# A change to a kernel

A Trainium2 kernel in raw Bass. Each change is traced through the code before it is run; then its result is given, and at the end why.

## The inputs

From the reference program:

~~~python
D_MODEL = 1024
BATCH = 1
SEQ = 512
DEPTH = 2
HEAD_DIM = 64
N_GROUP_HEADS = 4
GROUP_WIDTH = N_GROUP_HEADS * HEAD_DIM
MIX_WIDTH = 4 * GROUP_WIDTH
MLA_Q_RANK = 256
MLA_KV_RANK = 128
MLA_NOPE = 64
MLA_ROPE = 32
MLA_V = 64
SWA_KV_HEADS = 2
SWA_WINDOW = 128
IDX_HEADS = 8
IDX_DIM = 32
DSA_TOPK = 256
FOX_HEADS = 4
D_FF = 4 * D_MODEL
ROPE_THETA = 10000.0
Q_BLOCK = 128
EPS = 1e-6
IN_SPLITS = (
    MLA_Q_RANK, MLA_KV_RANK, MLA_ROPE,
    GROUP_WIDTH, SWA_KV_HEADS * HEAD_DIM, SWA_KV_HEADS * HEAD_DIM,
    GROUP_WIDTH, GROUP_WIDTH, GROUP_WIDTH, IDX_HEADS * IDX_DIM, IDX_DIM, IDX_HEADS,
    GROUP_WIDTH, GROUP_WIDTH, GROUP_WIDTH, FOX_HEADS,
)
IN_WIDTH = sum(IN_SPLITS)
DEPTH_2 = 1
HEADS_PER_GROUP = 8
ATTN_GROUPS = ((128, 1), (512, 4), (2048, 16))
N_GROUPS = len(ATTN_GROUPS)
N_ATTN_HEADS = N_GROUPS * HEADS_PER_GROUP
ATTN_WIDTH = HEADS_PER_GROUP * HEAD_DIM
QKV_WIDTH = N_GROUPS * 3 * ATTN_WIDTH
BLOCK = 128
POOL_WINDOWS = (2, 4, 8, 16)
def setup_inputs(seed=0):
    out = dict(first_inputs(seed))
    for name, value in second_inputs(seed + 1).items():
        if name != "x":
            out[name + "_2"] = value
    return out
def setup_inputs(seed=0):
    import zlib
    import numpy as np
    out = dict(_drawn_inputs(seed))
    spreads = {}
    factors = {'mla_q_norm': 8.0,
     'mla_kv_norm': 6.039,
     'swa_sinks': 8.0,
     'fox_b_f': 2.867,
     'norm_g_2': 3.683,
     'b_ada_2': 8.0,
     'pool_scale_2': 3.308}
    for name, (base, spread) in spreads.items():
        noise = np.random.default_rng([zlib.crc32(name.encode()), seed]).standard_normal(out[name].shape)
        drawn = base * np.exp(spread * noise) if base else spread * noise
        out[name] = __import__('jax').numpy.asarray(drawn.astype(out[name].dtype))
    for name, factor in factors.items():
        out[name] = (out[name] * factor).astype(out[name].dtype)
    return out
~~~

## The kernel

This version passes the check below. Parts that the changes do not touch are left out, as marked.

~~~python
from contextlib import ExitStack
import math
import numpy as np
import concourse.bass as bass
from concourse import mybir
F32 = mybir.dt.float32
F32R = mybir.dt.float32r
BF16 = mybir.dt.bfloat16
ALU = mybir.AluOpType
ACT = mybir.ActivationFunctionType
AX = mybir.AxisListType
P = 128
D_MODEL = 1024
SEQ = 512
DEPTH = 2
TT = SEQ // P
KT = D_MODEL // P
D_FF = 4 * D_MODEL
EPS = 1e-6
TOP_K = 128
HEADS = 4
HD = 64
MLA_ROPE = 32
MLA_QK = 96
ROUNDS = TOP_K // 8
FOX_K = HD + 2
NEG = -1e30
# ... lines 28 to 38 left out
HALF_K = KT // 2
RAW_SLOTS = 4
SPLIT_SLOTS = 2
# ... lines 42 to 45 left out
FFN_JOB = OUT_JOB + 2
FFN_GROUPS = 4
# ... lines 48 to 64 left out
    at, pt = qk_units(0), {}
# ... lines 66 to 79 left out
SM_EXP = 0
LAYER_SM = SM_EXP + 2 * TT
# ... lines 82 to 85 left out
    half = dim // 2
# ... lines 87 to 93 left out
    before = np.where(j > i, 0.0, NEG)
# ... lines 95 to 99 left out
B2_H = 8
B2_HEADS = B2_H * len(B2_WINDOW)
STRIDE = 4
NUM_BUCKETS = 32
SKEW = 3 * P
# ... lines 105 to 109 left out
COL_Z = 3 * 3 * D_ATTN
COL_U = COL_Z + D_ATTN
# ... lines 112 to 128 stand in the diff
assert TOTAL_PIECES % RAW_SLOTS == 0
def unit2(job):
    return UNIT0 + TT * job + TT * max(0, job - BRANCH if job < OUT2 else 2)
def piece2(job):
    return PIECE0 + 2 * job
# ... lines 134 to 136 left out
    return [(g, m, 2 * a, 2, 2 if m else 1) for m in range(TT) for a in range(2)]
# ... lines 138 to 145 stand in the diff
    hot = np.zeros((NUM_BUCKETS + 1, 3, SKEW), np.float32)
    for g, (win, dil) in enumerate(B2_WINDOW):
        step = dil if g < 2 else STRIDE
# ... lines 149 to 168 left out
FIRST_GROUP_PIECE = 2 * FFN_JOB
# ... lines 170 to 176 left out
UNITS_CREDIT, PAIR_CREDIT, IDX_CREDIT = TT, 2, 4
class Steps:
    def __init__(self, eng, sem):
        self.eng, self.sem, self.n = eng, sem, 0
    def done(self, ins):
        self.n += 1
        ins.then_inc(self.sem, 1)
        self.eng.wait_ge(self.sem, self.n)
# ... lines 185 to 187 left out
class Room:
    def __init__(self, nc, at):
        self.nc, self.at = nc, at
    def place(self, name, shape, dt=F32):
        t = self.nc.alloc_sbuf_tensor_at(name, shape, dt, offset=self.at)
        self.at += -(-(2 if dt == BF16 else 4) * math.prod(shape[1:]) // 32) * 32
        return t
def build(nc, A, out):
    ctx = ExitStack()
    with ctx:
        def sem(name):
            return ctx.enter_context(nc.semaphore(name))
        c_rope64 = nc.inline_tensor(rope_tables(HD), "rope64_table")
        c_rope32 = nc.inline_tensor(rope_tables(MLA_ROPE), "rope32_table")
        c_mask = nc.inline_tensor(mask_tables(), "mask_table")
# ... lines 203 to 208 stand in the diff
        raw = base.place("raw", [P, RAW_SLOTS, HALF_K, 512])
        w_hi = base.place("w_hi", [P, SPLIT_SLOTS, HALF_K, 512], F32R)
        w_lo = base.place("w_lo", [P, SPLIT_SLOTS, HALF_K, 512], F32R)
        masks = base.place("masks", [P, 5 * P])
        window, causal, upto = masks[:, 0:2 * P], masks[:, P:2 * P], masks[:, 2 * P:3 * P]
        ones, ident = masks[:, 3 * P:4 * P], masks[:, 4 * P:5 * P]
# ... lines 215 to 219 left out
        sumsq, var, std = (base.place(n, [P, TT]) for n in ("sumsq", "var", "std"))
        rstd, newton, inv_square = (base.place(n, [P, TT]) for n in ("rstd", "newton", "inv_square"))
# ... lines 222 to 227 stand in the diff
        hT_at = base.at
        room = Room(nc, hT_at)
        h_hi, h_lo = room.place("h_hi", [P, KT, SEQ], F32R), room.place("h_lo", [P, KT, SEQ], F32R)
        free_at = room.at
        room = Room(nc, hT_at)
# ... lines 233 to 236 left out
        room = Room(nc, free_at)
# ... lines 238 to 241 left out
        early = Room(nc, room.at)
        cqT, ckvT = early.place("cqT", [P, 2, SEQ]), early.place("ckvT", [P, SEQ])
        rows_v = room.place("rows_v", [P, TT, 512])
# ... lines 245 to 251 stand in the diff
        qiT, kiT = room.place("qiT", [P, 2, SEQ]), room.place("kiT", [P, SEQ])
# ... lines 253 to 260 left out
        room = Room(nc, xn_at)
# ... lines 262 to 280 stand in the diff
        sum_a, sum_b = room.place("sum_a", [P, TT, PACK]), room.place("sum_b", [P, TT, PACK])
        last_at = max(last_at, room.at)
        room = Room(nc, stage_at)
        at_hi, at_lo = room.place("at_hi", [P, 4, SEQ], F32R), room.place("at_lo", [P, 4, SEQ], F32R)
        pt_hi, pt_lo = room.place("pt_hi", [P, 4, SEQ], F32R), room.place("pt_lo", [P, 4, SEQ], F32R)
# ... lines 286 to 297 stand in the diff
        best, part_a, part_b = (room.place(n, [P, TT, B2_H]) for n in ("best", "part_a", "part_b"))
        G = ctx.enter_context(nc.psum_tensor("G", [P, 4, 512], F32))
        S = ctx.enter_context(nc.psum_tensor("S", [P, 4, 512], F32))
# ... lines 301 to 304 left out
        high_ready, low_ready = sem("high_ready"), sem("low_ready")
        pieces_asked = sem("pieces_asked")
        half_used = sem("half_used")
        bank_filled, bank_drained = sem("bank_filled"), sem("bank_drained")
        tr_filled, tr_drained = sem("tr_filled"), sem("tr_drained")
# ... lines 310 to 312 left out
        small_filled, small_drained = sem("small_filled"), sem("small_drained")
# ... lines 314 to 316 left out
        sumsq_ready, var_ready, std_ready, xn_ready, rstd_ready = (
# ... lines 318 to 321 left out
        mix_split = sem("mix_split")
        idx_rows_ready, gate_abs_ready, gate_exp_ready, log_f_ready = (
            sem(n) for n in ("idx_rows_ready", "gate_abs_ready", "gate_exp_ready", "log_f_ready"))
# ... lines 325 to 333 stand in the diff
        combine_max, combine_exp = sem("combine_max"), sem("combine_exp")
        pack_ready, pack_saved, pack_loaded = sem("pack_ready"), sem("pack_saved"), sem("pack_loaded")
        z_rows_ready, sigma_ready, pooled_ready = sem("z_rows_ready"), sem("sigma_ready"), sem("pooled_ready")
# ... lines 337 to 345 stand in the diff
                c0 = {Z_JOB: COL_Z, U_JOB: COL_U, ZP_JOB: COL_ZP, GATE_JOBS: COL_GA, GATE_JOBS + 1: COL_GA + 512,
                      GATE_JOBS + 2: COL_GP, GATE_JOBS + 3: COL_GP + 512}[job]
                w, k0 = A["w_in_2"], half * HALF_K
            elif job < OUT2:
                w, c0, k0 = A["w_pool_br_2"] if half else A["w_attn_br_2"], 512 * (job - BRANCH), 0
            else:
                w, c0, k0 = A["w_out_2"], 512 * (job - OUT2), half * HALF_K
            return w[0, k0 * P:(k0 + HALF_K) * P, c0:c0 + 512].rearrange("(k p) n -> p k n", p=P)
# ... lines 354 to 365 stand in the diff
                (gate_row[:], A["b_ada_2"][0:1, 2 * D_MODEL:3 * D_MODEL].broadcast_to([P, D_MODEL])),
                (pool_gain[:], column(A["pool_scale_2"][0, :])),
# ... lines 368 to 391 stand in the diff
                    sp.wait_ge(pack_saved, 16)
                    sp.dma_start(sum_b[:], merge_dram.rearrange("(t p) c -> p t c", p=P)).then_inc(pack_loaded, 16)
                if job == ZP_JOB:
                    sp.wait_ge(z_rows_ready, 1)
                    sp.dma_start(pool_w[:], A["pool_w_2"][0].rearrange("g c e -> c g e")).then_inc(pool_w_loaded, 16)
            for t in range(TT):
                sp.wait_ge(out_ready, t + 1)
                sp.dma_start(out[0, P * t:P * t + P, :], X[:, t, :]).then_inc(out_saved, 16)
            sp.wait_ge(out_saved, 16 * TT)
# ... lines 401 to 404 left out
        def second_scalar(act, split_high, square_sums, square_roots):
            def ahead(job, half):
                c = 2 * (job + 1) + half
                s = c % RAW_SLOTS
                act.wait_ge(raw_loaded[s], DEPTH * LAYER_LOADS[s] + 16 * (c // RAW_SLOTS + 1))
                if half:
                    act.wait_ge(bank_filled, unit2(job + 1))
                elif BRANCH <= job < OUT2:
                    act.wait_ge(bank_filled, unit2(job) + TT)
                else:
                    act.wait_ge(half_used, DEPTH * LAYER_JOBS + job + 1 - (2 if job >= OUT2 else 0))
                act.activation(w_hi[:, c % SPLIT_SLOTS], raw[:, c % RAW_SLOTS], ACT.Copy).then_inc(high_ready, 1)
            def columns_out(job, place, func=ACT.Copy, scale=1.0):
# ... lines 418 to 442 stand in the diff
                if k >= 2:
                    act.wait_ge(tr_drained, TR2_NORM + k - 1 + PAIR_CREDIT)
                act.activation(h_full[:, k % 2, :], S[:, k % 4, :], ACT.Identity, scale=mod[:, KT + k:KT + k + 1],
                               bias=mod[:, k:k + 1]).then_inc(full_ready, 1)
            for gn, g in enumerate(B2_GROUPS):
# ... lines 448 to 455 stand in the diff
                    it = item_base(g) + i
                    act.wait_ge(neg2_ready, it + 1)
                    for e in range(2):
                        part = own(g, by_tile(g, prob2[:, it % 2, e, :]), blocks)
                        for n in range(tiles):
                            h = 2 * (tile0 + n) + e
                            ins = act.activation(part[:, n, :], part[:, n, :], ACT.Exp,
                                                 bias=head_neg[:, g, m, h:h + 1],
                                                 accum_out=head_sum[:, g, m, h:h + 1])
# ... lines 465 to 489 left out
            for job in range(BRANCH, OUT2 + 1):
                ahead(job, 0)
# ... lines 492 to 506 stand in the diff
                dve.wait_ge(std_ready, root_no + 1)
# ... lines 508 to 540 stand in the diff
                dve.tensor_tensor(h_lo[:, k, :], h_full[:, k % 2, :], h_hi[:, k, :].bitcast(F32),
                                  ALU.subtract).then_inc(tr_drained, 1)
            def row_maxima(g, i):
                it = item_base(g) + i
                _, m, tile0, tiles, blocks = ITEMS2[g][i]
# ... lines 546 to 582 left out
            def combine(no, m_a, d_a, m_b, d_b, last):
# ... lines 584 to 602 left out
                for t in range(TT):
# ... lines 604 to 609 stand in the diff
                n = len(ITEMS2[g])
# ... lines 611 to 686 left out
            for j in range(2):
                for t in range(TT):
# ... lines 689 to 691 left out
                    dve.tensor_tensor(tmp, G[:, t, :], gate_row[:, at], ALU.mult).then_inc(bank_drained, 1)
                    dve.wait_ge(bank_drained, unit2(OUT2 + j) + t + 1 + UNITS_CREDIT)
# ... lines 694 to 736 stand in the diff
                pe.wait_ge(score_drained, SC0 + it + 1)
                q = slice(m, None, STRIDE) if g else slice(P * m, P * m + P)
# ... lines 739 to 771 left out
            for gn, g in enumerate(B2_GROUPS):
                all_drained(QKV + 3 * gn)
# ... lines 774 to 782 stand in the diff
# ... lines 783 to 857 left out
        def _(sp):
            def cols(w, l, half, c0, c1, k0=0):
                rows = slice((k0 + half * HALF_K) * P, (k0 + (half + 1) * HALF_K) * P)
# ... lines 861 to 864 left out
            for t in range(TT):
                sp.dma_start(X[:, t, :], A["x"][0, P * t:P * t + P, :]).then_inc(x_loaded, 16)
# ... lines 867 to 873 stand in the diff
# ... lines 874 to 884 left out
                    if c == 1:
                        sp.wait_ge(tr_drained, l * LAYER_TR + PAIR_CREDIT)
                        for dst, src in (
# ... lines 888 to 891 left out
                            (sinks[:], A["swa_sinks"][bass.ds(l, 1), :].broadcast_to([P, HEADS])),
# ... lines 893 to 904 stand in the diff
                        n0, kh = 512 * (job % 2), slice(half * HALF_K, (half + 1) * HALF_K)
# ... lines 906 to 908 left out
                        else:
# ... lines 910 to 915 stand in the diff
# ... lines 916 to 925 left out
            def scale_probs(i, done):
                pool.wait_ge(inv_ready, done + (i + 1))
# ... lines 928 to 934 stand in the diff
# ... lines 935 to 945 left out
        def _(act):
# ... lines 947 to 953 left out
            def square_sums(rows, tile_added=None):
                for t in range(TT):
                    if tile_added:
                        tile_added(t)
                    ins = act.activation(rows[:, t, :], X[:, t, :], ACT.Square, accum_out=sumsq[:, t:t + 1])
                ins.then_inc(sumsq_ready, 1)
            def square_roots(root_no):
                act.wait_ge(var_ready, root_no + 1)
                act.activation(std[:], var[:], ACT.Sqrt).then_inc(std_ready, 1)
            def high_T(gain, tr, first=0, end=KT):
                for k in range(first, end):
                    act.wait_ge(tr_filled, tr + (k + 1))
                    scale = 1.0 if gain is None else gain[:, k:k + 1]
                    act.activation(h_hi[:, k, :], S[:, k % 4, :], ACT.Copy, scale=scale).then_inc(hi_ready, 1)
            act.wait_ge(slots_cleared, 1)
            for c in range(2):
# ... lines 970 to 976 stand in the diff
                    c = 2 * (job + 1) + half
                    s = c % RAW_SLOTS
                    upto = loads_upto(c) if job + 1 < FFN_JOB else LOADS_TO_GROUPS[s] + 16
                    split_high(c, l * LAYER_LOADS[s] + upto, jobs + (job + 1))
# ... lines 981 to 1120 left out
        def _(dve):
# ... lines 1122 to 1139 left out
            def normal_rows(norm_no, root_no, rows):
                inverse_norms(norm_no, root_no)
                for t in range(TT):
                    ins = dve.tensor_scalar(rows[:, t, :], X[:, t, :], rstd[:, t:t + 1], None, ALU.mult)
                return ins
# ... lines 1145 to 1162 left out
            dve.wait_ge(x_loaded, 16 * TT)
# ... lines 1164 to 1170 stand in the diff
                    dve.wait_ge(bank_drained, unit + (TT * (job + 1) + UNITS_CREDIT))
                dve.wait_ge(params_loaded, l * 96 + 96)
# ... lines 1173 to 1178 stand in the diff
                dve.tensor_copy(k_idx4[:].rearrange("p t (c d) -> p t c d", c=4), key).then_inc(idx_rows_ready, 1)
# ... lines 1180 to 1304 left out
                for i in range(NI + 2):
# ... lines 1306 to 1318 left out
                    if i == ROUNDS:
                        mark(3)
                        dve.engine_nop().then_inc(heads_ready, 1)
                for k in range(KT):
# ... lines 1323 to 1330 stand in the diff
                        dve.scalar_tensor_tensor(dst, G[:, t, :], factor, dst, ALU.mult, ALU.add).then_inc(bank_drained, 1)
# ... lines 1332 to 1334 left out
                low_T(gain2, l * HI_PER_LAYER + 2 * KT, HALF_K, KT)
# ... lines 1336 to 1344 stand in the diff
                        step.done(dve.tensor_tensor(square[:], relu[:, n % 2, :], relu[:, n % 2, :], ALU.mult))
                        step.done(dve.tensor_copy(u_hi[:, n, :], square[:]))
                        dve.tensor_tensor(u_lo[:, n, :], square[:], u_hi[:, n, :].bitcast(F32),
                                          ALU.subtract).then_inc(hidden_split, 1)
# ... lines 1349 to 1356 stand in the diff
            def three(dst, a_hi, a_lo, b_hi, b_lo, first, last):
                pe.matmul(dst, a_hi, b_hi, start=first, stop=False)
                pe.matmul(dst, a_hi, b_lo, start=False, stop=False)
                return pe.matmul(dst, a_lo, b_hi, start=False, stop=last)
            def product(unit, number, operands, n=512, inputs_ready=None, between=None):
                for half in range(2):
                    if inputs_ready:
                        inputs_ready(half)
                    pe.wait_ge(low_ready, number + (half + 1 + RAW_SLOTS))
                    for t in range(TT):
                        if half == 0:
                            pe.wait_ge(bank_drained, unit + (t + 1))
                        for kk in range(HALF_K):
                            ins = three(G[:, t, 0:n], *operands(t, half * HALF_K + kk, half, kk),
                                        half == 0 and kk == 0, half == 1 and kk == HALF_K - 1)
                        if half:
                            ins.then_inc(bank_filled, 1)
                    if half == 0:
                        ins.then_inc(half_used, 1)
                        if between:
                            between()
# ... lines 1378 to 1380 left out
            def in_columns(hi, lo):
                return lambda t, k, s, kk: (w_hi[:, s, kk, P * t:P * t + P], w_lo[:, s, kk, P * t:P * t + P],
                                            hi[:, k, :], lo[:, k, :])
            def turn_unit(tr, bank, parts):
                pe.wait_ge(tr_drained, tr + 1)
                turn(bank, parts)
# ... lines 1387 to 1393 left out
            def turn_rows(tr, rows_of, first=0, end=KT):
                for k in range(first, end):
                    pe.wait_ge(tr_drained, tr + (max(k - 3, 0) + PAIR_CREDIT))
# ... lines 1397 to 1403 stand in the diff
                    n = PROJ_N[job]
                    product(unit + TT * job, number + 2 * job, in_rows(h_hi, h_lo, n), n, inputs_ready)
                pe.wait_ge(bank_drained, unit + (UNITS_CREDIT + 1 - TT))
                turn_rows(tr + TR_NORM1, x_columns, 0, HALF_K)
# ... lines 1408 to 1413 stand in the diff
                    turn_unit(tr + (TR_IDX + n), S[:, 2 + (TR_IDX + n) % 2, :],
# ... lines 1415 to 1562 left out
    arrays, ins, outs = {}, {}, []
# ... lines 1564 to 1566 left out
        ins[name] = nc.dram_tensor(f"in_{name}_dram", a.shape, _mybir.dt.from_np(a.dtype), kind="ExternalInput").ap()
# ... lines 1568 to 1574 left out
~~~

## The check

Each version is built for the chip and then run in the instruction-level simulator with its race detector on. The run must end, and the outputs must be finite and agree with the reference within bounds. A version can fail by a data race, a semaphore race, a deadlock, NaN or inf, wrong values, a read of memory that it has not written, or a refusal by the build. The simulator fills memory that was never written with NaN and refuses most reads of bytes that still belong to an earlier tile.

## Change 1, to the kernel above

~~~diff
--- before.py
+++ after.py
@@ -112,17 +112,17 @@
 COL_ZP = COL_U + 512
 COL_GA = COL_ZP + 512
 COL_GP = COL_GA + D_MODEL
-ADA = 0
-QKV = 6
-Z_JOB, U_JOB, ZP_JOB = 15, 16, 17
-GATE_JOBS = 18
-BRANCH = 22
-OUT2 = 24
+QKV = 0
+Z_JOB, U_JOB, ZP_JOB = 9, 10, 11
+GATE_JOBS = 12
+BRANCH = 16
+OUT2 = 18
+ADA_TILES = KT // FFN_GROUPS
+ADA_PARTS = 3 * ADA_TILES
 UNIT0 = DEPTH * LAYER_UNITS
 PIECE0 = DEPTH * LAYER_PIECES
 TR0 = DEPTH * LAYER_TR
-SM2_BIAS = DEPTH * LAYER_SM
-SM2_POOL = SM2_BIAS + B2_HEADS
+SM2_POOL = DEPTH * LAYER_SM
 SC0 = DEPTH * LAYER_SC
 OV0 = DEPTH * LAYER_OV
 TOTAL_PIECES = PIECE0 + 2 * (OUT2 + 2)
@@ -138,8 +138,7 @@
 ITEMS2 = {g: items2(g) for g in B2_GROUPS}
 def item_base(g):
     return sum(len(ITEMS2[x]) for x in B2_GROUPS[:B2_GROUPS.index(g)])
-TR2_MOD = TR0
-TR2_NORM = TR2_MOD + 4
+TR2_NORM = TR0
 TR2_ATT = TR2_NORM + KT
 TR2_Z = TR2_ATT + 2 * sum(len(x) for x in ITEMS2.values())
 def bucket_tables():
@@ -203,6 +202,7 @@
         c_hot = nc.inline_tensor(bucket_tables(), "bucket_table")
         c_count = nc.inline_tensor(count_table(), "count_table")
         skew_dram = nc.dram_tensor("skew_scratch", [B2_HEADS, P, SKEW], F32, kind="Internal").ap()
+        line_dram = nc.dram_tensor("line_scratch", [B2_HEADS, SKEW], F32, kind="Internal").ap()
         merge_dram = nc.dram_tensor("merge_scratch", [SEQ, PACK], F32, kind="Internal").ap()
         base = Room(nc, -(-nc.sbuf_base // 64) * 64)
         X = base.place("X", [P, TT, D_MODEL])
@@ -222,6 +222,7 @@
         m_sumsq, m_var, m_std, m_rstd, m_newton = (
             base.place(n, [P, 2 * TT]) for n in ("m_sumsq", "m_var", "m_std", "m_rstd", "m_newton"))
         top8 = base.place("top8", [P, 8])
+        c_col = base.place("c_col", [P, KT])
         neg_max = base.place("neg_max", [P, 2, 2])
         row_sum, sink_term = base.place("row_sum", [P, 4, 2]), base.place("sink_term", [P, 4, 2])
         inv_sum = base.place("inv_sum", [P, 4, 2])
@@ -245,7 +246,11 @@
         assert early.at <= room.at
         fox_q, fox_k = (room.place(n, [P, TT, HEADS, FOX_K]) for n in ("fox_q", "fox_k"))
         mla_q, mla_k = (room.place(n, [P, TT, HEADS, MLA_QK]) for n in ("mla_q", "mla_k"))
+        early = Room(nc, room.at - 4 * TT * HEADS * MLA_QK)
+        hot, line = early.place("hot", [P, 3, SKEW]), early.place("line", [P, 3, SKEW])
+        rel_row = early.place("rel_row", [P, B2_HEADS])
         mla_v = room.place("mla_v", [P, TT, HEADS * HD])
+        assert early.at <= room.at
         dead_at = room.at
         w_uq, w_ukv = room.place("w_uq", [P, 2, HEADS * MLA_QK]), room.place("w_ukv", [P, HEADS * 2 * HD])
         k_idx4 = room.place("k_idx4", [P, TT, 4 * 32])
@@ -262,19 +267,17 @@
         junk = room.place("junk", [P, TT, D_MODEL])
         u_hi, u_lo = room.place("u_hi", [P, KT, SEQ], F32R), room.place("u_lo", [P, KT, SEQ], F32R)
         relu, square = room.place("relu", [P, 2, SEQ]), room.place("square", [P, SEQ])
+        ada_sum = room.place("ada_sum", [P, 3 * D_MODEL])
+        ada_end = room.at
+        w_ada = Room(nc, free_at).place("w_ada", [P, ADA_TILES, 3 * D_MODEL])
         room = Room(nc, free_at)
         xn2 = room.place("xn2", [P, TT, D_MODEL])
-        cb_hi, cb_lo = room.place("cb_hi", [P, KT, P], F32R), room.place("cb_lo", [P, KT, P], F32R)
+        room = Room(nc, room.at + 8 * D_MODEL)
         h_full = room.place("h_full", [P, 2, SEQ])
-        hot = room.place("hot", [P, 3, SKEW])
-        stage_at = room.at
-        stage = room.place("stage", [P, B2_HEADS, SKEW])
-        rel_wide = room.place("rel_wide", [P, B2_HEADS, P])
         last_at = room.at
         room = Room(nc, free_at)
         qkv = room.place("qkv", [P, 16, SEQ])
-        assert room.at <= stage_at
-        room = Room(nc, stage_at)
+        stage_at = room.at
         bias_far = room.place("bias_far", [P, 2, B2_H, P])
         bias_near = room.place("bias_near", [P, B2_H, 2 * P])
         prob2, probT2 = room.place("prob2", [P, 2, 2, SEQ]), room.place("probT2", [P, 2, 2, SEQ])
@@ -286,12 +289,13 @@
         win = room.place("win", [P, 3, PAD + SEQ])
         pool_w = room.place("pool_w", [P, 4, P])
         assert room.at <= last_at
+        assert ada_end <= last_at
         room = Room(nc, last_at)
         gate_row, gain_row = room.place("gate_row", [P, D_MODEL]), room.place("gain_row", [P, D_MODEL])
-        rel_row = room.place("rel_row", [P, B2_HEADS])
         mod_b, mod = room.place("mod_b", [P, 2 * KT]), room.place("mod", [P, 2 * KT])
-        norm_col, c_col, pool_gain = (
-            room.place(n, [P, k]) for n, k in (("norm_col", KT), ("c_col", KT), ("pool_gain", 4)))
+        norm_col, pool_gain = room.place("norm_col", [P, KT]), room.place("pool_gain", [P, 4])
+        halves = room.place("halves", [P, 2, 2, TT])
+        var2, root2, rstd2, newton2 = (room.place(n, [P, 2, TT]) for n in ("var2", "root2", "rstd2", "newton2"))
         inv_count = room.place("inv_count", [P, len(POOL_WINDOWS), PAD])
         head_max, head_neg, head_sum = (
             room.place(n, [P, 3, TT, B2_H]) for n in ("head_max", "head_neg", "head_sum"))
@@ -325,9 +329,13 @@
         heads_ready = sem("heads_ready")
         rel_used, neg_max_ready, hidden_split = sem("rel_used"), sem("neg_max_ready"), sem("hidden_split")
         dve_step = sem("dve_step")
-        b2_loaded, gain2_loaded, c_ready = sem("b2_loaded"), sem("gain2_loaded"), sem("c_ready")
-        rel_ready, skew_saved, bias_loaded = (
-            sem(n) for n in ("rel_ready", "skew_saved", "bias_loaded"))
+        b2_loaded, gain2_loaded = sem("b2_loaded"), sem("gain2_loaded")
+        rel_ready, line_filled, line_ready, line_saved = (
+            sem(n) for n in ("rel_ready", "line_filled", "line_ready", "line_saved"))
+        skew_saved, bias_loaded = sem("skew_saved"), sem("bias_loaded")
+        c_loaded, ada_loaded, ada_free, ada_ready = (sem(n) for n in ("c_loaded", "ada_loaded", "ada_free", "ada_ready"))
+        mod_filled, mod_taken, scaled_ready = sem("mod_filled"), sem("mod_taken"), sem("scaled_ready")
+        half_squared, xn2_ready = sem("half_squared"), sem("xn2_ready")
         x_scaled, hot_loaded, pool_w_loaded = sem("x_scaled"), sem("hot_loaded"), sem("pool_w_loaded")
         mod_ready, full_ready, neg2_ready, prob2_ready = (
             sem(n) for n in ("mod_ready", "full_ready", "neg2_ready", "prob2_ready"))
@@ -337,9 +345,7 @@
         split_ready, out_ready, out_saved = sem("split_ready"), sem("out_ready"), sem("out_saved")
         block = ctx.enter_context(nc.Block())
         def weights2(job, half):
-            if job < QKV:
-                w, c0, k0 = A["w_ada_2"], 512 * job, half * HALF_K
-            elif job < Z_JOB:
+            if job < Z_JOB:
                 g, s = B2_GROUPS[(job - QKV) // 3], (job - QKV) % 3
                 w, c0, k0 = A["w_in_2"], COL_QKV + (3 * g + s) * D_ATTN, half * HALF_K
             elif job < BRANCH:
@@ -354,12 +360,10 @@
         def skewed(h0, heads, first, width):
             return bass.AP(tensor=skew_dram.tensor, offset=h0 * P * SKEW + P - 1 + first,
                            ap=[[SKEW - 1, P], [P * SKEW, heads], [1, width]])
-        def second_loads(sp):
+        def second_params(sp):
             sp.wait_ge(tr_drained, TR0 + PAIR_CREDIT)
             column = lambda v: v.rearrange("(k p) -> p k", p=P)
             for dst, src in (
-                (c_col[:], column(A["c_2"][0, :])),
-                (rel_row[0:NUM_BUCKETS, :], A["rel_bias_2"]),
                 (gain_row[:], A["final_norm"].unsqueeze(0).broadcast_to([P, D_MODEL])),
                 (norm_col[:], column(A["norm_g_2"][0, :])),
                 (mod_b[:], column(A["b_ada_2"][0, 0:2 * D_MODEL])),
@@ -368,24 +372,21 @@
                 (inv_count[:], c_count[:, :, :]),
             ):
                 sp.dma_start(dst, src, allow_slow_non_contiguous=True).then_inc(b2_loaded, 16)
+        def second_loads(sp):
             for job in range(OUT2 + 2):
                 for half in range(2):
                     c = 2 * job + half
                     sp.wait_ge(low_ready, PIECE0 + c + 1)
                     sp.dma_start(raw[:, c % RAW_SLOTS], weights2(job, half)).then_inc(raw_loaded[c % RAW_SLOTS], 16)
-                if job == 1:
-                    sp.wait_ge(bank_drained, UNIT0 + UNITS_CREDIT)
-                    sp.dma_start(hot[0:NUM_BUCKETS + 1], c_hot[:, :, :]).then_inc(hot_loaded, 16)
                 if job == QKV:
-                    sp.wait_ge(small_drained, SM2_BIAS + B2_HEADS + PAIR_CREDIT)
-                    sp.dma_start(skew_dram.rearrange("h p u -> p h u"), stage[:]).then_inc(skew_saved, 16)
-                    sp.wait_ge(x_scaled, 1)
-                    sp.dma_start(gain_row[:], A["final_g_2"].unsqueeze(0).broadcast_to([P, D_MODEL])
-                                 ).then_inc(gain2_loaded, 16)
+                    sp.wait_ge(xn2_ready, TT)
                     sp.wait_ge(skew_saved, 16)
                     for g in (1, 2):
                         sp.dma_start(bias_far[:, g - 1], skewed(g * B2_H, B2_H, P, P)).then_inc(bias_loaded, 16)
                     sp.dma_start(bias_near[:], skewed(0, B2_H, 0, 2 * P)).then_inc(bias_loaded, 16)
+                    sp.wait_ge(x_scaled, 1)
+                    sp.dma_start(gain_row[:], A["final_g_2"].unsqueeze(0).broadcast_to([P, D_MODEL])
+                                 ).then_inc(gain2_loaded, 16)
                 if job == QKV + 7:
                     sp.wait_ge(pack_ready, 1)
                     sp.dma_start(merge_dram.rearrange("(p m) c -> p m c", m=STRIDE), sum_a[:]).then_inc(pack_saved, 16)
@@ -418,25 +419,18 @@
                 for t in range(TT):
                     act.wait_ge(bank_filled, unit2(job) + t + 1)
                     act.activation(qkv[:, place + t, :], G[:, t, :], func, scale=scale).then_inc(bank_drained, 1)
-            def bias_rows(job):
-                for h in range(4 * job, 4 * job + 4):
-                    act.wait_ge(small_filled, SM2_BIAS + h + 1)
-                    act.activation(stage[:, h, :], S[:, h % 2, 0:SKEW], ACT.Copy).then_inc(small_drained, 1)
-            square_sums(xn2, lambda t: act.wait_ge(bank_drained, UNIT0 + t + 1))
-            square_roots(DEPTH)
-            ahead(ADA, 0)
-            ahead(ADA, 1)
-            bias_rows(0)
-            ahead(ADA + 1, 0)
-            act.wait_ge(x_scaled, 1)
-            square_sums(xn2)
-            square_roots(DEPTH + 1)
-            ahead(ADA + 1, 1)
-            bias_rows(1)
-            for job in range(2, QKV):
-                ahead(job, 0)
-                ahead(job, 1)
-                bias_rows(job)
+            for half in range(2):
+                at = slice(512 * half, 512 * half + 512)
+                for t in range(TT):
+                    act.wait_ge(scaled_ready, TT * half + t + 1)
+                    for n, rows in enumerate((xn2, X)):
+                        k = 2 * (TT * half + t) + n
+                        if k >= 2:
+                            act.wait_ge(half_squared, k - 1)
+                        act.activation(h_full[:, n, :], rows[:, t, at], ACT.Square,
+                                       accum_out=halves[:, half, n, t:t + 1]).then_inc(half_squared, 1)
+            act.wait_ge(var_ready, DEPTH + 1)
+            act.activation(root2[:], var2[:], ACT.Sqrt).then_inc(std_ready, 1)
             act.wait_ge(mod_ready, 1)
             for k in range(KT):
                 act.wait_ge(tr_filled, TR2_NORM + k + 1)
@@ -448,8 +442,6 @@
                 for s in range(3):
                     job = QKV + 3 * gn + s
                     ahead(job, 0)
-                    if gn == 0 and s == 0:
-                        act.wait_ge(skew_saved, 16)
                     columns_out(job, 4 * s)
                     ahead(job, 1)
                 for i, (_, m, tile0, tiles, blocks) in enumerate(ITEMS2[g]):
@@ -492,15 +484,8 @@
                 ahead(job, 1)
             act.wait_ge(x_scaled, 2)
             square_sums(xn2)
-            square_roots(DEPTH + 2)
+            square_roots(DEPTH + 1)
         def second_vector(dve, step, root, normal_rows):
-            dve.wait_ge(b2_loaded, 8 * 16)
-            wide = c_col[:].unsqueeze(2).broadcast_to([P, KT, P])
-            step.done(dve.tensor_copy(cb_hi[:], wide))
-            dve.tensor_tensor(cb_lo[:], wide, cb_hi[:].bitcast(F32), ALU.subtract).then_inc(c_ready, 1)
-            step.done(dve.memset(rel_row[NUM_BUCKETS:NUM_BUCKETS + 1, :], NEG))
-            dve.tensor_copy(rel_wide[0:NUM_BUCKETS + 1], rel_row[0:NUM_BUCKETS + 1, :].unsqueeze(2).broadcast_to(
-                [NUM_BUCKETS + 1, B2_HEADS, P])).then_inc(rel_ready, 1)
             def scaled_rows(norm_no, root_no):
                 dve.wait_ge(sumsq_ready, norm_no + 1)
                 dve.tensor_scalar(var[:], sumsq[:], 1.0 / D_MODEL, EPS, ALU.mult, ALU.add).then_inc(var_ready, 1)
@@ -508,33 +493,26 @@
                 root(var[:], std[:], rstd[:], newton[:])
                 for t in range(TT):
                     yield dve.scalar_tensor_tensor(X[:, t, :], X[:, t, :], rstd[:, t:t + 1], gain_row[:], ALU.mult, ALU.mult)
-            def take_modulation(job):
-                dve.wait_ge(bank_filled, unit2(job) + TT)
-                if job < 4:
-                    if job >= 2:
-                        dve.wait_ge(tr_filled, TR2_MOD + job - 1)
-                    ins = dve.tensor_copy(h_full[:, job % 2, :], G[:, job, :])
-                else:
-                    at = slice(512 * (job - 4), 512 * (job - 3))
-                    ins = dve.tensor_tensor(gate_row[:, at], G[:, job - 4, :], gate_row[:, at], ALU.add)
-                ins.then_inc(bank_drained, TT)
-            def modulation_columns(job):
-                at = slice(4 * job, 4 * job + 4)
-                dve.wait_ge(tr_filled, TR2_MOD + job + 1)
-                dve.tensor_tensor(mod[:, at], S[:, 2 + job % 2, 0::P], mod_b[:, at], ALU.add).then_inc(tr_drained, 1)
-            for ins in scaled_rows(2 * DEPTH, DEPTH):
-                pass
-            ins.then_inc(x_scaled, 1)
-            dve.wait_ge(x_scaled, 1)
-            take_modulation(0)
-            normal_rows(2 * DEPTH + 1, DEPTH + 1, xn2).then_inc(xn_ready, 1)
-            for job in range(1, QKV):
-                take_modulation(job)
-                if job <= 4:
-                    modulation_columns(job - 1)
-            dve.wait_ge(tr_drained, TR2_NORM + PAIR_CREDIT)
+            dve.wait_ge(half_squared, 4 * TT)
+            total = newton2[:]
+            step.done(dve.tensor_tensor(total, halves[:, 0], halves[:, 1], ALU.add))
+            dve.tensor_scalar(var2[:, 1, :], total[:, 1, :], 1.0 / D_MODEL, EPS, ALU.mult, ALU.add)
+            step.done(dve.tensor_scalar(var2[:, 0, :], total[:, 0, :], 1.0 / D_MODEL, None, ALU.mult))
+            step.done(dve.scalar_tensor_tensor(var2[:, 0, :], var2[:, 1, :], EPS, var2[:, 0, :], ALU.mult, ALU.add))
+            dve.engine_nop().then_inc(var_ready, 1)
+            dve.wait_ge(mod_filled, 1)
+            step.done(dve.tensor_tensor(mod[:], S[:, 3, 0:2 * KT], mod_b[:], ALU.add))
             dve.scalar_tensor_tensor(mod[:, KT:2 * KT], mod[:, KT:2 * KT], 1.0, norm_col[:], ALU.add,
                                      ALU.mult).then_inc(mod_ready, 1)
+            dve.wait_ge(std_ready, DEPTH + 1)
+            root(var2[:], root2[:], rstd2[:], newton2[:])
+            for t in range(TT):
+                dve.tensor_scalar(xn2[:, t, :], xn2[:, t, :], rstd2[:, 0, t:t + 1], None, ALU.mult).then_inc(xn2_ready, 1)
+                if t == 0:
+                    for n in range(2):
+                        at = slice(512 * n, 512 * n + 512)
+                        ins = dve.tensor_tensor(gate_row[:, at], S[:, 1 + n, :], gate_row[:, at], ALU.add)
+                    ins.then_inc(mod_taken, 1)
             for k in range(KT):
                 dve.wait_ge(full_ready, k + 1)
                 step.done(dve.tensor_copy(h_hi[:, k, :], h_full[:, k % 2, :]))
@@ -604,6 +582,9 @@
                     dst = qkv[:, 12 + t, :] if last else sum_a[:, t, ov]
                     ins = dve.tensor_tensor(dst, sum_a[:, t, ov], sum_b[:, t, ov], ALU.add)
                 return ins
+            for t in range(TT):
+                ins = dve.scalar_tensor_tensor(X[:, t, :], X[:, t, :], rstd2[:, 1, t:t + 1], gain_row[:], ALU.mult, ALU.mult)
+            ins.then_inc(x_scaled, 1)
             dve.wait_ge(bias_loaded, 3 * 16)
             for gn, g in enumerate(B2_GROUPS):
                 row_maxima(g, 0)
@@ -694,43 +675,31 @@
                     step.done(dve.tensor_tensor(X[:, t, at], X[:, t, at], tmp, ALU.add))
             dve.engine_nop().then_inc(x_scaled, 1)
             dve.wait_ge(gain2_loaded, 16)
-            for ins in scaled_rows(2 * DEPTH + 2, DEPTH + 2):
+            for ins in scaled_rows(2 * DEPTH, DEPTH + 1):
                 ins.then_inc(out_ready, 1)
         def second_tensor(pe, three, product, in_rows, in_columns, turn_rows, turn_unit):
             def all_drained(job):
                 pe.wait_ge(bank_drained, unit2(job) + UNITS_CREDIT)
             def every_fourth(hi, lo):
                 return lambda t, k, s, kk: (hi[:, k, t::STRIDE], lo[:, k, t::STRIDE], w_hi[:, s, kk, :], w_lo[:, s, kk, :])
-            pe.wait_ge(c_ready, 1)
-            all_drained(ADA)
-            for job in range(QKV):
-                if job >= 4:
-                    all_drained(job - 3)
-                for half in range(2):
-                    pe.wait_ge(low_ready, piece2(job) + half + 1 + RAW_SLOTS)
-                    for kk in range(HALF_K):
-                        k = half * HALF_K + kk
-                        ins = three(G[:, job % 4, :], cb_hi[:, k, :], cb_lo[:, k, :], w_hi[:, half, kk, :],
-                                    w_lo[:, half, kk, :], k == 0, k == KT - 1)
-                    if half:
-                        ins.then_inc(bank_filled, TT)
-                    else:
-                        ins.then_inc(half_used, 1)
-                if job == 0:
-                    pe.wait_ge(hot_loaded, 16)
-                    pe.wait_ge(rel_ready, 1)
-                for h in range(4 * job, 4 * job + 4):
-                    pe.wait_ge(small_drained, SM2_BIAS + h + 1)
-                    pe.matmul(S[:, h % 2, 0:SKEW], rel_wide[0:NUM_BUCKETS + 1, h, :], hot[0:NUM_BUCKETS + 1, h // B2_H, :],
-                              start=True, stop=True).then_inc(small_filled, 1)
-                if 1 <= job <= 4:
-                    all_drained(job)
-                    turn_unit(TR2_MOD + job - 1, S[:, 2 + (job - 1) % 2, :],
-                              lambda t: h_full[:, (job - 1) % 2, P * t:P * t + P])
-            pe.wait_ge(xn_ready, 1)
-            pe.wait_ge(small_drained, SM2_BIAS + B2_HEADS + PAIR_CREDIT)
-            turn_rows(TR2_NORM, lambda k, t: xn2[:, t, P * k:P * k + P])
-            pe.wait_ge(tr_drained, TR2_NORM + KT + PAIR_CREDIT)
+            pe.wait_ge(ada_ready, 1)
+            for k in range(2 * KT):
+                pe.matmul(S[:, 3, k:k + 1], ada_sum[:, P * k:P * k + P], ones[:, 0:1], start=True, stop=True)
+            for n in range(2):
+                at = slice(2 * D_MODEL + 512 * n, 2 * D_MODEL + 512 * n + 512)
+                ins = pe.matmul(S[:, 1 + n, :], ones, ada_sum[:, at], start=True, stop=True)
+            ins.then_inc(mod_filled, 1)
+            pe.wait_ge(tr_drained, TR2_NORM + PAIR_CREDIT)
+            pe.wait_ge(mod_ready, 1)
+            for t in range(TT):
+                pe.wait_ge(xn2_ready, t + 1)
+                for k in range(HALF_K):
+                    if t == 0 and k == 1:
+                        pe.wait_ge(mod_taken, 1)
+                    ins = pe.transpose(S[:, k, P * t:P * t + P], xn2[:, t, P * k:P * k + P], ident)
+                    if t == TT - 1:
+                        ins.then_inc(tr_filled, 1)
+            turn_rows(TR2_NORM, lambda k, t: xn2[:, t, P * k:P * k + P], HALF_K, KT)
             def give_scores(g, i):
                 it = item_base(g) + i
                 _, m, tile0, tiles, blocks = ITEMS2[g][i]
@@ -774,9 +743,9 @@
                 for s in range(3):
                     job = QKV + 3 * gn + s
                     rows = every_fourth(h_hi, h_lo) if g else in_rows(h_hi, h_lo)
-                    product(unit2(job), piece2(job), rows if s == 2 else in_columns(h_hi, h_lo))
+                    ready = (lambda half: pe.wait_ge(tr_drained, TR2_NORM + HALF_K * (half + 1) + PAIR_CREDIT)) if job == QKV else None
+                    product(unit2(job), piece2(job), rows if s == 2 else in_columns(h_hi, h_lo), inputs_ready=ready)
                 all_drained(QKV + 3 * gn + 3)
-                pe.wait_ge(small_drained, SM2_BIAS + B2_HEADS + PAIR_CREDIT)
                 n = len(ITEMS2[g])
                 give_scores(g, 0)
                 for i in range(n):
@@ -867,7 +836,7 @@
             sp.dma_start(masks[:], c_mask[:, :]).then_inc(const_loaded, 16)
             sp.dma_start(rope64[:], c_rope64[:, :, :, :]).then_inc(const_loaded, 16)
             sp.dma_start(rope32[:], c_rope32[:, :, :, :]).then_inc(const_loaded, 16)
-            with sp.Fori(0, DEPTH) as l:
+            for l in range(DEPTH):
                 number = l * LAYER_PIECES
                 for c in range(FIRST_GROUP_PIECE):
                     job, half, slot = c // 2, c % 2, c % RAW_SLOTS
@@ -893,12 +862,24 @@
                             (gate_bias[:], A["fox_b_f"][bass.ds(l, 1), :].broadcast_to([P, HEADS])),
                         ):
                             sp.dma_start(dst, src, allow_slow_non_contiguous=True).then_inc(params_loaded, 16)
+                    if c == 3 and l == 0:
+                        sp.dma_start(hot[0:NUM_BUCKETS + 1], c_hot[:, :, :]).then_inc(hot_loaded, 16)
+                        sp.dma_start(rel_row[0:NUM_BUCKETS, :], A["rel_bias_2"]).then_inc(hot_loaded, 16)
+                        sp.dma_start(c_col[:], A["c_2"][0, :].rearrange("(k p) -> p k", p=P),
+                                     allow_slow_non_contiguous=True).then_inc(c_loaded, 16)
+                    if c == 6 and l == 0:
+                        sp.wait_ge(line_ready, 1)
+                        sp.dma_start(line_dram.rearrange("(g h) u -> h g u", h=B2_H), line[0:B2_H]).then_inc(line_saved, 16)
+                    if c == FIRST_GROUP_PIECE - 1 and l == 0:
+                        sp.wait_ge(line_saved, 16)
+                        sp.dma_start(skew_dram, line_dram.unsqueeze(1).broadcast_to([B2_HEADS, P, SKEW])
+                                     ).then_inc(skew_saved, 16)
                     if c == 7:
                         sp.dma_start(w_uq[:], A["mla_w_uq"][bass.ds(l, 1), :, :].rearrange("l (k p) n -> p (l k) n", p=P)
                                      ).then_inc(mla_w_loaded, 16)
                         sp.dma_start(w_ukv[:], A["mla_w_ukv"][bass.ds(l, 1), :, :].rearrange("l p n -> p (l n)")
                                      ).then_inc(mla_w_loaded, 16)
-                with sp.Fori(0, FFN_GROUPS) as g:
+                def group_loads(g):
                     for c in range(2 * GROUP_JOBS):
                         job, half, slot = c // 2, c % 2, c % RAW_SLOTS
                         slot_free(number + (g * (2 * GROUP_JOBS) + (FIRST_GROUP_PIECE + c + 1)))
@@ -910,6 +891,19 @@
                             src = A["w_down"].rearrange("l (g k p) n -> l g p k n", p=P, g=FFN_GROUPS)[
                                 bass.ds(l, 1), bass.ds(g, 1), :, kh, n0:n0 + 512].rearrange("l g p k n -> p (l g k) n")
                         sp.dma_start(raw[:, slot], src).then_inc(raw_loaded[slot], 16)
+                        if c == 4 and l == DEPTH - 1:
+                            sp.wait_ge(ada_free, g + 1)
+                            rows = slice(ADA_TILES * g * P, ADA_TILES * (g + 1) * P)
+                            sp.dma_start(w_ada[:], A["w_ada_2"][0, rows, :].rearrange("(k p) n -> p k n", p=P)
+                                         ).then_inc(ada_loaded, 16)
+                if l == DEPTH - 1:
+                    for g in range(FFN_GROUPS):
+                        group_loads(g)
+                        if g == 0:
+                            second_params(sp)
+                else:
+                    with sp.Fori(0, FFN_GROUPS) as g:
+                        group_loads(g)
             second_loads(sp)
         @block.gpsimd
         def _(pool):
@@ -928,7 +922,7 @@
                 part = prob[:, i % 2, :, 0:P * len(key_tiles(i))]
                 inverse = inv_sum[:, i % 4, :].unsqueeze(2).broadcast_to([P, 2, part.shape[2]])
                 pool.tensor_tensor(part, part, inverse, ALU.mult).then_inc(prob_scaled, 1)
-            with pool.Fori(0, DEPTH) as l:
+            for l in range(DEPTH):
                 number = l * LAYER_PIECES
                 for c in range(2 * OUT_JOB + 2):
                     split_low(number + c, c)
@@ -970,7 +964,7 @@
                 act.wait_ge(raw_loaded[c], 16)
                 act.activation(w_hi[:, c], raw[:, c], ACT.Copy).then_inc(high_ready, 1)
             act.wait_ge(x_loaded, 16 * TT)
-            with act.Fori(0, DEPTH) as l:
+            for l in range(DEPTH):
                 unit, tr, small, jobs = l * LAYER_UNITS, l * LAYER_TR, l * LAYER_SM, l * LAYER_JOBS
                 item0, turns = l * NI, l * LAYER_TURNS
                 def ahead(job, half):
@@ -1164,7 +1158,7 @@
             dve.wait_ge(const_loaded, 48)
             dve.tensor_copy(ident_few[:], ident)
             dve.tensor_copy(window_few[:], window)
-            with dve.Fori(0, DEPTH) as l:
+            for l in range(DEPTH):
                 unit, tr, small, item0 = l * LAYER_UNITS, l * LAYER_TR, l * LAYER_SM, l * NI
                 turns, evens = l * LAYER_TURNS, l * HALF_TURNS
                 def stored(job):
@@ -1173,6 +1167,10 @@
                 low_T(gain1, l * HI_PER_LAYER)
                 inverse_norms(l * 2, l)
                 dve.engine_nop().then_inc(rstd_ready, 1)
+                if l == 0:
+                    dve.memset(rel_row[NUM_BUCKETS:NUM_BUCKETS + 1, :], NEG).then_inc(rel_ready, 1)
+                    dve.wait_ge(line_filled, 1)
+                    dve.tensor_copy(line[0:B2_H], S[0:B2_H, 0:3, 0:SKEW]).then_inc(line_ready, 1)
                 stored(JOB_IDX)
                 rotate(lambda t: rows_idx[:, t, 0:288].rearrange("p (h d) -> p h d", h=9), rope32, 9, 16)
                 key = rows_idx[:, :, 256:288].unsqueeze(2).broadcast_to([P, TT, 4, 32])
@@ -1323,8 +1321,8 @@
                     dve.wait_ge(hi_ready, l * HI_PER_LAYER + (KT + k + 1))
                     dve.tensor_tensor(h_lo[:, k, :], mixed("ABCD"[k // 2], k % 2), h_hi[:, k, :].bitcast(F32),
                                       ALU.subtract).then_inc(mix_split, 1)
-                def add_to_x(first_unit, col, scale=None):
-                    for t in range(TT):
+                def add_to_x(first_unit, col, scale=None, tiles=range(TT)):
+                    for t in tiles:
                         dve.wait_ge(bank_filled, first_unit + (t + 1))
                         dst = X[:, t, 512 * col:512 * col + 512]
                         factor = 1.0 if scale is None else scale[:, t:t + 1]
@@ -1336,9 +1334,10 @@
                 step.done(mean_squares(l * 2 + 1))
                 step.done(dve.reciprocal(inv_square[:], var[:]))
                 step.restart()
-                with dve.Fori(0, FFN_GROUPS) as g:
+                def group(g):
                     unit_g = unit + g * (TT * GROUP_JOBS)
                     hidden = l * LAYER_HIDDEN + g * HIDDEN_UNITS
+                    last = l == DEPTH - 1
                     for n in range(HIDDEN_UNITS):
                         dve.wait_ge(bank_drained, unit_g + (TT * FFN_JOB + n + 1 + UNITS_CREDIT))
                         dve.wait_ge(hidden_split, hidden + (n + PAIR_CREDIT))
@@ -1349,8 +1348,38 @@
                     for j in range(2):
                         first = unit_g + TT * (FFN_JOB + 2 + j)
                         dve.wait_ge(bank_drained, first + UNITS_CREDIT)
-                        add_to_x(first, j, inv_square)
+                        for t in range(TT):
+                            if last:
+                                add_modulation(g, TT * j + t)
+                            add_to_x(first, j, inv_square, [t])
+                            if last and g == FFN_GROUPS - 1:
+                                if t == 0 and j == 0:
+                                    dve.wait_ge(b2_loaded, 6 * 16)
+                                dve.wait_ge(bank_drained, first + (t + 1 + UNITS_CREDIT))
+                                at = slice(512 * j, 512 * j + 512)
+                                dve.tensor_tensor(xn2[:, t, at], X[:, t, at], gain_row[:, at], ALU.mult
+                                                  ).then_inc(scaled_ready, 1)
                     step.restart()
+                def add_modulation(g, n):
+                    if n == 0:
+                        dve.wait_ge(ada_loaded, 16 * (g + 1))
+                    if n >= ADA_PARTS:
+                        return
+                    tile, at = n // 3, slice(D_MODEL * (n % 3), D_MODEL * (n % 3) + D_MODEL)
+                    k = ADA_TILES * g + tile
+                    step.done(dve.scalar_tensor_tensor(ada_sum[:, at], w_ada[:, tile, at], c_col[:, k:k + 1], ada_sum[:, at],
+                                                       ALU.mult, ALU.add))
+                    if n == ADA_PARTS - 1:
+                        dve.engine_nop().then_inc(ada_free if g < FFN_GROUPS - 1 else ada_ready, 1)
+                if l == DEPTH - 1:
+                    dve.wait_ge(c_loaded, 16)
+                    step.done(dve.memset(ada_sum[:], 0.0))
+                    dve.engine_nop().then_inc(ada_free, 1)
+                    for g in range(FFN_GROUPS):
+                        group(g)
+                else:
+                    with dve.Fori(0, FFN_GROUPS) as g:
+                        group(g)
             second_vector(dve, step, inverse_root, normal_rows)
         @block.tensor
         def _(pe):
@@ -1397,7 +1426,7 @@
                     turn(S[:, k % 4, :], lambda t: rows_of(k, t))
             pe.wait_ge(const_loaded, 48)
             pe.wait_ge(x_loaded, 16 * TT)
-            with pe.Fori(0, DEPTH) as l:
+            for l in range(DEPTH):
                 unit, tr, small, item0 = l * LAYER_UNITS, l * LAYER_TR, l * LAYER_SM, l * NI
                 number, turns, halves = l * LAYER_PIECES, l * LAYER_TURNS, l * HALF_TURNS
                 def project(job, inputs_ready=None):
@@ -1408,6 +1437,14 @@
                 pe.wait_ge(bank_drained, unit + UNITS_CREDIT)
                 turn_rows(tr + TR_NORM1, x_columns, HALF_K, KT)
                 project(JOB_IDX, lambda half: pe.wait_ge(tr_drained, tr + (TR_NORM1 + HALF_K * (half + 1) + PAIR_CREDIT)))
+                if l == 0:
+                    pe.wait_ge(hot_loaded, 32)
+                    pe.wait_ge(rel_ready, 1)
+                    for g in range(3):
+                        ins = pe.matmul(S[0:B2_H, g, 0:SKEW], rel_row[0:NUM_BUCKETS + 1, B2_H * g:B2_H * g + B2_H],
+                                        hot[0:NUM_BUCKETS + 1, g, :], start=True, stop=True)
+                    ins.then_inc(line_filled, 1)
+                    pe.wait_ge(line_ready, 1)
                 project(JOB_A)
                 pe.wait_ge(idx_rows_ready, l + 1)
                 for n in range(3):
~~~

### Trace

1. Hunks in order.
- Constants: the six ADA jobs go; QKV=0, OUT2=18, ADA_TILES=2, ADA_PARTS=6, TR2_NORM=TR0.
- DRAM `line_scratch` is added, and SBUF `c_col` moves to `base`.
- `hot`, `line`, `rel_row` are laid from the start of `mla_k`; `ada_sum` follows `square`; `w_ada` sits at `free_at`.
- `stage`, `cb_*` and `rel_wide` go, and `stage_at` moves.
- New semaphores.
- SP: `second_params` is split off, the `skew_saved` place moves.
- ACT: half-row squares into `h_full`.
- DVE: `var2`/`rstd2`, `mod`, `gate_row`, X scaling later.
- PE: modulation from `ada_sum` in S banks 1 to 3, transposes tile by tile, bias lines in S[0:8, 0:3].
- Layer loops become Python loops; the FFN groups of the last layer are unrolled on SP and DVE.

2. Piece counts. TOTAL_PIECES = PIECE0 + 40, and 40 % 4 = 0. unit2(0) = UNIT0, so `product` waits bank_drained UNIT0+1..4, which the last down job supplies with the four credits. `ahead(0,0)` takes c=2 and waits half_used DEPTH*LAYER_JOBS+1, incremented by half 0 of job 0. `ahead(0,1)` waits bank_filled UNIT0+4, met by job 0. These agree.

3. Norm counters. Layers leave var_ready and std_ready at DEPTH. The middle norm makes DEPTH+1 and the final one uses root_no DEPTH+1, waiting DEPTH+2. sumsq_ready stands at 2*DEPTH and the final pass waits 2*DEPTH+1. x_scaled is 1 after the X scaling and 2 before the final squares. No mismatch.

4. Parameter loads. Old 8 loads, new list: gain_row, norm_col, mod_b, gate_row, pool_gain, inv_count, six; `b2_loaded, 6 * 16` matches. They go to `last_at` and above, while `ada_end <= last_at` protects FFN buffers. The wait on `TR0 + PAIR_CREDIT` is met once layer transposes are drained, before the last groups. SP does not block.

5. Does xn2 overwrite unread `w_ada`? Both start at free_at. Part n = TT*j+t reads bytes 4096n to 4096n+4095. xn2[:, t, half j] writes from 4096t+2048j. At j=0,t=0 part 0 was read, then bytes 0 to 2047 are written. At t=3 part 3 (12288) was read, then 12288 is written. At j=1 the parts are 4 and 5, at 16384 and above, outside xn2's 16384 bytes. Each part is closed by `step.done`. Safe.

6. ada_free protocol. The memset gives 1, groups 0 to 2 give 2, 3, 4; SP waits g+1 = 1..4 at c==4. The last part of group g-1 needs only pieces already issued. Group 3 raises ada_ready. ada_loaded is awaited at 16(g+1), each load issued after the previous one was consumed. No deadlock and no mixed increments.

7. Overlap of `w_ada` (24576 bytes) and `h_full` (24576 to 28671) with u_hi, which starts at xn_at+16384. To be without overlap, this needs xn_at at least free_at+12288. The defining line is left out, so the trace does not charge it.

8. Squares. ACT trips k=0..15; k=2 waits half_squared 1, k=15 waits 14. DVE waits 16. ACT then waits var_ready before Sqrt and before reusing h_full, which covers trips 14 and 15. The formula var2[0] = mean((Xg)^2) + EPS*(mean(X^2)+EPS) equals the two-stage norm. X is scaled later with rstd2[1]. Values agree.

9. PSUM in the second block. Bank 3 gets 16 columns, each a single matmul with start=True; first_mm clears bits, not data, per the Trainium skill's "PSUM — Partial Sum Buffer", so earlier columns remain. DVE reads bank 3 before mod_ready; PE waits mod_ready, writes bank 0, and waits mod_taken before bank 1. DVE reads banks 1 and 2 before mod_taken. Every engine pair has a wait. tr_filled rises 4 on t=3, then turn_rows(4..8) waits on the drains. `product` waits TR2_NORM+4(half+1)+2. Good.

10. Bias line. The lhsT is [33, 8], rhs is [33, 384], out S[0:8, g, 0:384], all legal. Rows 0..31 come by DMA (hot_loaded 32), row 32 by the DVE memset (rel_ready). S was drained: the second half of JOB_IDX waited for all norm-1 drains. PE then waits line_ready before reusing S. DVE reaches line_filled after low_T, so nothing cycles. skew_dram is copied after line_saved; the bias loads wait skew_saved.

11. Removed waits: `act.wait_ge(skew_saved,16)` was on the DMA from `stage`, which is gone. The bias loads wait `xn2_ready`, TT, which follows mod_filled, so ada_sum has been read. Fine.

12. Bytes of `early`: hot 4608, line 4608, rel_row 96, together 9312 of 6144+4096 = 10240. The assert holds. `line` spans offsets 4608 to 9215 from the start of mla_k: all of mla_k's t=3 (4608 to 6143) and the first 3072 bytes of mla_v.

13. Who orders the mla_k/mla_v writes of layer 0 after the reads of `line`? DVE's write to line is before its own later work, and PE is done with hot and rel_row before line_ready. But the DMA `line_dram... , line[0:B2_H]` issued by SP at c==6 reads line on partitions 0 to 7 and signals only line_saved. That name is new, so no unchanged hidden line can wait on it. The only wait is SP's, at c == FIRST_GROUP_PIECE - 1, the last OUT piece. MLA rows feed attention, which comes before the OUT product and cannot depend on that late wait. So mla_k[.., t=3] and mla_v are overwritten with no completion wait on this DMA.

14. Could `mla_w_loaded` order it? Those loads are issued at c==7, later on the same SP queue. The Trainium skill's "DMA: Bandwidth & Descriptors" says a later completion leaves earlier reads finished only within one engine's queue, and names the completion semaphore as the kernel author's ordering. Silicon may thus be benign for writers gated by those weights, but a detector that tracks semaphores would see an unordered read and write. A writer not gated by the weights would not even have that. The writing lines are left out, so their exact gate stays unseen.

15. Weighing. Counters, banks and values close. The remaining fault is the DMA read of `line` against the first MLA row writes in layer 0, present on every schedule as a missing edge, though its report depends on how queue order is counted. The unseen xn_at is a smaller risk. The forecast is a data race.

Verdict before the run: it fails with a data race (chance of passing: 42 in 100).

### Result

The version passed the check.

## Why change 1 passed

A near version failed with a semaphore race:

~~~text
SemaphoreRace: The program ends on core 0 but no engine of the core is ordered after these semaphore increments. Wait for each on core 0 before the program ends (a plain Pool drain also waits for Pool's own DMAs):
  semaphore $156 skew_saved: SP (I-239) (incremented it to 16)
~~~

From that version to this one:

~~~diff
--- before.py
+++ after.py
@@ -381,4 +381,5 @@
                 if job == QKV:
                     sp.wait_ge(xn2_ready, TT)
+                    sp.wait_ge(skew_saved, 16)
                     for g in (1, 2):
                         sp.dma_start(bias_far[:, g - 1], skewed(g * B2_H, B2_H, P, P)).then_inc(bias_loaded, 16)
~~~

The delicate place is the DRAM round trip for the bias. SP issues `sp.dma_start(skew_dram, line_dram...)` with `.then_inc(skew_saved, 16)` at the last piece before the FFN groups of layer 0. Much later, at `job == QKV`, SP issues loads that read it through `skewed(...)`. Both are DMAs from one issuer, and "DMA: Bandwidth & Descriptors" states that a shared queue does not order a read after an earlier DMA's write; only the full completion count does. `sp.wait_ge(skew_saved, 16)` stands before the first `bias_far` load and supplies that.

The near version lacks exactly that line. `sp.wait_ge(xn2_ready, TT)` remains, but it is not a wait on `skew_saved`. Change 1 also removes ACT's old wait, so SP's is the only printed wait left, and the message reports `skew_saved` at 16 with no engine ordered after it. The deciding rule in the message is that some engine of the core must be ordered after a DMA's increment, such as this one, before the program ends.

The write's own input is also closed: `sp.wait_ge(line_saved, 16)` precedes it.

On a chip. No chip run of this version is shown, and a pass in the simulator leaves that open.

The trace in hindsight. Steps 13 and 14 went wrong. Step 13 treated `line_saved` as the only possible order between the DMA reading `line[0:B2_H]` and later writes to `mla_k` and `mla_v`. Step 14 then supposed that a detector "would see an unordered read and write", which no printed line or message showed.

The printed order gave a counterargument, whose queue-order half step 14 had rightly stated. The read is issued at `c == 6`, the `w_uq` and `w_ukv` loads at `c == 7`, all on SP. The read's leading dim is 8, the loads' is 128, so by the skill page they use the lowest 8 and all 16 engines. A later completion on an engine's queue means earlier descriptors there have finished reading, so a wait on `mla_w_loaded` covers this read. `mla_v` likely depends on those weights. The exact gate of the `mla_k` writers is not printed, so "present on every schedule as a missing edge" in step 15 was unsupported.

Step 10 did name the `skew_saved` wait that mattered, but the last step gave it no weight.

To carry over. When a DRAM scratch write is moved far ahead of the DMA that reads it, check that a wait for its full completion count still precedes the read. For a DMA that only reads SBUF, also check whether a later awaited DMA on the same queue and engines covers the read before calling a later overwrite a race.
